# A change to a kernel

A Trainium2 kernel in Tile for eight cores. Each change is traced through the code before it is run; then its result is given, and at the end why.

## The inputs

From the reference program:

~~~python
D_MODEL = 1024
BATCH = 1
SEQ = 1024
DEPTH = 1
MEM_LEN = 256
CONV_CH = D_MODEL
CONV_K = 31
DIFF_HEADS = D_MODEL // 128
DIFF_HEAD_DIM = 64
DIFF_V_DIM = 2 * DIFF_HEAD_DIM
DIFF_WIDTH = DIFF_HEADS * DIFF_V_DIM
X_HEADS = 4
X_HEAD_DIM = D_MODEL // X_HEADS
X_WIDTH = X_HEADS * X_HEAD_DIM
N_BRANCH = 3
Q_BLOCK = 128
IN_SIZES = (
    2 * CONV_CH,
    CONV_CH,
    DIFF_WIDTH,
    DIFF_WIDTH,
    DIFF_WIDTH,
    DIFF_WIDTH,
    X_WIDTH,
    X_WIDTH,
    N_BRANCH * D_MODEL,
)
IN_COLS = sum(IN_SIZES)
IN_SPLITS = tuple(int(c) for c in np.cumsum(IN_SIZES)[:-1])
kernel_name = "hybrid_conformer_diffattn_memxattn_gated"
_drawn_inputs = setup_float32
def setup_float32(seed: int = 0) -> dict:
    key = jax.random.key(0)
    ks = jax.random.split(key, 24)
    f32 = jnp.float32
    L, D = DEPTH, D_MODEL
    def nrm(k, shape, scale):
        return jax.random.normal(k, shape, f32) * scale
    def gain(k, shape):
        return 1.0 + 0.05 * jax.random.normal(k, shape, f32)
    return {
        "x": jax.random.normal(ks[0], (BATCH, SEQ, D), f32),
        "mem": jax.random.normal(ks[1], (BATCH, MEM_LEN, D), f32),
        "norm_g": gain(ks[2], (L, D)),
        "mem_norm_g": gain(ks[3], (L, D)),
        "w_in": nrm(ks[4], (L, D, IN_COLS), D ** -0.5),
        "conv_dw": nrm(ks[5], (L, CONV_K, CONV_CH), CONV_K ** -0.5),
        "conv_dw_b": nrm(ks[6], (L, CONV_CH), 0.02),
        "conv_ln_g": gain(ks[7], (L, CONV_CH)),
        "conv_ln_b": nrm(ks[8], (L, CONV_CH), 0.02),
        "w_conv_proj": nrm(ks[9], (L, CONV_CH, D), CONV_CH ** -0.5),
        "diff_qn_g": gain(ks[10], (L, DIFF_HEAD_DIM)),
        "diff_kn_g": gain(ks[11], (L, DIFF_HEAD_DIM)),
        "lambda_q1": nrm(ks[12], (L, DIFF_HEAD_DIM), 0.1),
        "lambda_k1": nrm(ks[13], (L, DIFF_HEAD_DIM), 0.1),
        "lambda_q2": nrm(ks[14], (L, DIFF_HEAD_DIM), 0.1),
        "lambda_k2": nrm(ks[15], (L, DIFF_HEAD_DIM), 0.1),
        "diff_subln_g": gain(ks[16], (L, DIFF_V_DIM)),
        "w_diff_proj": nrm(ks[17], (L, DIFF_WIDTH, D), DIFF_WIDTH ** -0.5),
        "w_mem_kv": nrm(ks[18], (L, D, 2 * X_WIDTH), D ** -0.5),
        "x_qn_g": gain(ks[19], (L, X_HEAD_DIM)),
        "x_kn_g": gain(ks[20], (L, X_HEAD_DIM)),
        "w_x_proj": nrm(ks[21], (L, X_WIDTH, D), X_WIDTH ** -0.5),
        "w_out": nrm(ks[22], (L, D, D), D ** -0.5),
    }
def setup_float32(seed=0):
    import zlib
    import numpy as np
    out = dict(_drawn_inputs(seed))
    spreads = {}
    factors = {'mem_norm_g': 8.0,
     'conv_dw_b': 7.5,
     'conv_ln_g': 15.86,
     'conv_ln_b': 41.654,
     'diff_qn_g': 4.55,
     'diff_kn_g': 4.884,
     'lambda_q1': 3.276,
     'lambda_q2': 200.0,
     'diff_subln_g': 13.503,
     'x_qn_g': 8.0,
     'x_kn_g': 8.0}
    for name, (base, spread) in spreads.items():
        noise = np.random.default_rng([zlib.crc32(name.encode()), seed]).standard_normal(out[name].shape)
        drawn = base * np.exp(spread * noise) if base else spread * noise
        out[name] = __import__('jax').numpy.asarray(drawn.astype(out[name].dtype))
    for name, factor in factors.items():
        out[name] = (out[name] * factor).astype(out[name].dtype)
    return out
def setup_inputs():
    return {k: jnp.asarray(v).astype(jnp.bfloat16) for k, v in setup_float32(0).items()}
~~~

## The kernel

This version passes the check below.

~~~python
import numpy as np
import concourse.bass as bass
from concourse import mybir
from concourse.libnrt import PhysicalAddress, get_dma_mask_from_physical, logical_to_physical_core_id
BF = mybir.dt.bfloat16
F32 = mybir.dt.float32
H16 = mybir.dt.float16
AF = mybir.ActivationFunctionType
OP = mybir.AluOpType
AX = mybir.AxisListType
G8 = ("core_a", "core_b", "hbm")
GROUPS = [list(range(8))]
SET_N = "natural_log_exp_and_others"
SET_S = "silu_and_others"
SET_E = "exp_and_others"
def input_shard_spec():
    return {
        "conv_dw": (None, None, G8),
        "conv_dw_b": (None, G8),
    }
def gather_and_store(tc, cc, sems, oall, oact, store):
    for arm in tc.SwitchCoreId([mybir.EngineType.Pool, mybir.EngineType.SP], n=256):
        rank = arm.logical % 8
        phys = [logical_to_physical_core_id(arm.logical - rank + i, arm.node_id_4 & 1, trn_type="TRN2")
                for i in range(8)]
        pa = PhysicalAddress.from_phys(phys[0])
        masks = [get_dma_mask_from_physical(p, phys[0]) for p in phys]
        for n, sem in enumerate(sems):
            cc.remote_dma(oall[:, 1 - n // 2, n % 2, rank], oact[:, 1 - n // 2, n % 2], remote_sem=sem, pid=pa.pnc, routing_id=pa.rid,
                          dma_engine_mask=masks[rank])
        if rank == 0:
            for n, sem in enumerate(sems):
                cc.wait_inc(sem, sum(m.bit_count() for m in masks), acquire=[oall[:, 1 - n // 2, n % 2]])
                store(n)
def kernel(tc, ins, outs):
    nc = tc.nc
    out = outs[0]
    ds = bass.ds
    slopes = nc.inline_tensor(
        np.repeat((2.0 ** -np.arange(1, 9)).astype(np.float32)[:, None], 128, 1), name="slopes"
    )
    with (
        tc.sbuf_pool(name="persist", bufs=1) as P,
        tc.sbuf_pool(name="work", bufs=2) as W,
        tc.psum_pool(name="psum", bufs=1) as PS,
        tc.manual_schedule(),
    ):
        def mm(dt=F32):
            return PS.tile([128, 512] if dt == F32 else [128, 1024], dt, name="mm", tag="mm", bufs=3)
        def big(dt=F32):
            return PS.tile([128, 1024] if dt == F32 else [128, 2048], dt, name="s", tag="s", bufs=2)
        pid = nc.sync.partition_id()
        hoff = (pid // 2) * 256
        c128 = pid * 128
        pe_half = nc.tensor.partition_id() % 2
        hT = P.tile([128, 2, 8, 8, 64], H16, name="hT", tag="hT")
        cin = P.tile([128, 8, 2, 128], BF, name="cin")
        xin = P.tile([128, 8, 2, 64], BF, name="xin")
        din = P.tile([128, 2, 8, 64], BF, name="din")
        xo = P.tile([128, 1024], BF, name="xo", tag="xo")
        xrows = ins["x"][0].rearrange("(h t) f -> h t f", h=2)
        for h in range(2):
            nc.sync.dma_start(out=xo[64 * h:64 * h + 64], in_=xrows[h, ds(pid * 64, 64)])
        memn = P.tile([128, 2, 1024], BF, name="memn", tag="e4", bufs=2)
        nc.sync.dma_start(out=memn[:], in_=ins["mem"][0].rearrange("(b p) f -> p b f", p=128))
        win = ins["w_in"][0].rearrange("(k p) c -> p k c", p=128)
        wkv = ins["w_mem_kv"][0].rearrange("(k p) c -> p k c", p=128)
        def load_w(name, src, width=128):
            t = P.tile([128, 8, width], BF, name=name, tag=f"w{width}", bufs=7 if width == 128 else 4)
            nc.sync.dma_start(out=t[:], in_=src)
            return t
        wxk = load_w("wxk", wkv[:, :, ds(hoff, 256)], 256)
        wxv = load_w("wxv", wkv[:, :, ds(1024 + hoff, 256)], 256)
        wb = load_w("wb", win[:, :, ds(1024 + c128, 128)])
        slope = P.tile([128, 1], F32, name="slope")
        nc.sync.dma_start(out=slope[:], in_=slopes[ds(pid, 1), :].rearrange("a p -> p a"))
        ident = P.tile([128, 128], BF, name="ident")
        nc.gpsimd.memset(ident[:], 1.0)
        nc.gpsimd.affine_select(out=ident[:], in_=ident[:], compare_op=OP.is_equal, fill=0.0, base=0,
                                pattern=[[-1, 128]], channel_multiplier=1)
        idh = P.tile([128, 128], H16, name="idh")
        nc.gpsimd.tensor_copy(idh[:], ident[:])
        eps6 = P.tile([128, 1], F32, name="eps6")
        nc.gpsimd.memset(eps6[:], 1e-6)
        eps5 = P.tile([128, 1], F32, name="eps5")
        nc.gpsimd.memset(eps5[:], 1e-5)
        vec = P.tile([128, 72], F32, name="vec")
        cols = {}
        def col(key):
            return vec[:, cols[key][0]:cols[key][0] + cols[key][1]]
        def vrows(specs, base):
            n = sum(k for _, _, k, _ in specs)
            t = P.tile([n, 128], BF, name=f"vr{base}")
            r0 = 0
            for eng, key, k, srcs in specs:
                w = 128 // len(srcs)
                for j, src in enumerate(srcs):
                    eng.dma_start(out=t[r0:r0 + k, w * j:w * j + w], in_=src)
                cols[key] = (base + r0, k)
                r0 += k
            return t, n
        def vk(key):
            return [ins[key][0].rearrange("(k p) -> k p", p=128)]
        vrA, nA = vrows([(nc.scalar, "norm_g", 8, vk("norm_g")), (nc.scalar, "mem_norm_g", 8, vk("mem_norm_g")),
                         (nc.scalar, "x_kn_g", 2, vk("x_kn_g"))], 0)
        nc.scalar.preload_act_table_set(SET_N)
        vrB, nB = vrows([(nc.scalar, "conv_dw", 31, [ins["conv_dw"][0]]), (nc.scalar, "conv_dw_b", 1, vk("conv_dw_b")),
                         (nc.gpsimd, "conv_ln_g", 8, vk("conv_ln_g")), (nc.gpsimd, "conv_ln_b", 8, vk("conv_ln_b")),
                         (nc.gpsimd, "x_qn_g", 2, vk("x_qn_g")), (nc.gpsimd, "diff_subln_g", 1, vk("diff_subln_g")),
                         (nc.gpsimd, "diff_qn_g", 1, [ins["diff_qn_g"][:]] * 2),
                         (nc.gpsimd, "diff_kn_g", 1, [ins["diff_kn_g"][:]] * 2)], nA)
        o256 = P.tile([128, 128], BF, name="o256")
        nc.gpsimd.memset(o256[:], 1.0 / 256)
        ng, mg, xkg = col("norm_g"), col("mem_norm_g"), col("x_kn_g")
        def rstd(dst, src, scale, eps):
            nc.scalar.activation(dst, src, AF.Ln, bias=eps[:], scale=scale)
            nc.scalar.activation(dst, dst, AF.Exp, scale=-0.5)
        with tc.collective(
            replica_groups=GROUPS,
            shared_outs=[hT[:], cin[:], xin[:], din[:]],
            sems=7,
            stream="main",
        ) as cc:
            sems = list(cc.sems)
            def bcast(dst, src, cc=cc, sems=sems, **pat):
                s = sems.pop(0)
                inc = cc.remote_dma_broadcast_einops(dst, src, remote_sem=s, **pat)
                cc.wait_inc(s, inc, acquire=[dst])
            pv = mm(BF)
            nc.tensor.transpose(pv[:, 0:nA], vrA[:], ident[0:nA, 0:nA])
            nc.vector.tensor_copy(vec[:, 0:nA], pv[:, 0:nA])
            junk = P.tile([128, 1024], BF, name="junk", tag="vn")
            ss = P.tile([128, 1], F32, name="ss")
            xh = P.tile([128, 1024], H16, name="xh", tag="xh")
            hs = P.tile([128, 2, 8, 64], H16, name="hs", tag="hs")
            nc.vector.tensor_tensor_reduce(junk[:], xo[:], xo[:], 1.0, 0.0, OP.mult, OP.add, ss[:])
            rstd(ss[:], ss[:], 1.0 / 1024, eps6)
            nc.vector.tensor_scalar(xh[:], xo[:], ss[:], None, OP.mult)
            ph = mm(H16)
            for k in range(8):
                nc.tensor.transpose(ph[:, k * 128:(k + 1) * 128], xh[:, k * 128:(k + 1) * 128], idh[:])
            phv = ph[:].rearrange("p (k h t) -> p k h t", k=8, h=2)
            for h in range(2):
                nc.vector.tensor_tensor(hs[:, h], phv[:, :, h], ng.unsqueeze(2).broadcast_to([128, 8, 64]), OP.mult)
                bcast(hT[:, h], hs[:, h], repeat="R p k t -> S p R k t")
            hown = P.tile([128, 8, 2, 64], H16, name="hown")
            for h in range(2):
                nc.gpsimd.tensor_copy(hown[:, :, h], hs[:, h])
            hown = hown[:].rearrange("p k h t -> p k (h t)")
            wa = P.tile([128, 8, 128], BF, name="wa", tag="w128", bufs=7)
            nc.vector.memset(wa[:, 0, 0:1], 0.0)
            nc.sync.dma_start(out=wa[:], in_=win[:, :, ds(c128, 128)])
            wcg = load_w("wcg", win[:, :, ds(2048 + c128, 128)])
            wdg = load_w("wdg", win[:, :, ds(6144 + c128, 128)])
            wxg = load_w("wxg", win[:, :, ds(8192 + hoff, 256)], 256)
            wq = load_w("wq", win[:, :, ds(3072 + c128, 128)])
            wk = load_w("wk", win[:, :, ds(4096 + c128, 128)])
            wv = load_w("wv", win[:, :, ds(5120 + c128, 128)])
            wxq = load_w("wxq", win[:, :, ds(7168 + hoff, 256)], 256)
            xo2 = P.tile([128, 2, 512], BF, name="xo2", tag="xo")
            for h in range(2):
                for q in range(2):
                    nc.sync.dma_start(out=xo2[64 * q:64 * q + 64, h],
                                      in_=xrows[h, ds(pid * 64, 64), q * 512:q * 512 + 512])
            def load_big(src, n, tag="wbig", bufs=6):
                t = P.tile([128, 8, 512], BF, name="wbig", tag=tag, bufs=bufs)
                nc.sync.dma_start(out=t[:], in_=src[:, :, n * 512:(n + 1) * 512])
                return t
            wm = [[load_big(win[:, :, 9216 + 1024 * i:10240 + 1024 * i], n) for n in range(2)] for i in range(3)]
            wov = ins["w_out"][0].rearrange("(k p) c -> p k c", p=128)
            mh = P.tile([128, 2, 1024], H16, name="mh", tag="e4", bufs=2)
            mT = P.tile([128, 8, 256], H16, name="mT", tag="e4", bufs=2)
            mss = P.tile([128, 2], F32, name="mss")
            junk2 = P.tile([128, 1024], BF, name="junk2", tag="kT")
            for b in range(2):
                nc.scalar.activation(junk2[:], memn[:, b], AF.Square, accum_out=mss[:, b:b + 1])
            rstd(mss[:], mss[:], 1.0 / 1024, eps6)
            pm = big(H16)
            for b in range(2):
                nc.vector.tensor_scalar(mh[:, b], memn[:, b], mss[:, b:b + 1], None, OP.mult)
            for k in range(8):
                for b in range(2):
                    nc.tensor.transpose(pm[:, k * 256 + b * 128:k * 256 + (b + 1) * 128],
                                        mh[:, b, k * 128:(k + 1) * 128], idh[:])
            for k in range(8):
                src = pm[:, k * 256:(k + 1) * 256]
                if k % 2:
                    nc.vector.tensor_scalar(mT[:, k], src, mg[:, k:k + 1], None, OP.mult)
                else:
                    nc.scalar.activation(mT[:, k], src, AF.Copy, scale=mg[:, k:k + 1])
            xkT = P.tile([128, 2, 256], H16, name="xkT")
            xvn = P.tile([128, 2, 256], BF, name="xvn")
            xkr = W.tile([128, 512], F32, name="xkr", tag="sb")
            def mem_k():
                pk = mm()
                for d in range(2):
                    for k in range(8):
                        nc.tensor.matmul(pk[:, d * 256:(d + 1) * 256], lhsT=wxk[:, k, d * 128:(d + 1) * 128],
                                         rhs=mT[:, k], start=k == 0, stop=k == 7)
                nc.vector.tensor_copy(xkr[:], pk[:])
            def mem_v():
                pvv = mm()
                for b in range(2):
                    for k in range(8):
                        nc.tensor.matmul(pvv[:, b * 256:(b + 1) * 256], lhsT=mT[:, k, b * 128:(b + 1) * 128],
                                         rhs=wxv[:, k], start=k == 0, stop=k == 7)
                nc.vector.tensor_copy(xvn[:].rearrange("p a b -> p (a b)"), pvv[:])
            pv2 = mm(BF)
            nc.tensor.transpose(pv2[:, 0:nB], vrB[:], ident[0:nB, 0:nB])
            nc.vector.tensor_copy(vec[:, nA:nA + nB], pv2[:, 0:nB])
            cb, lng, lnb, kg = col("conv_dw_b"), col("conv_ln_g"), col("conv_ln_b"), col("diff_kn_g")
            xqg = P.tile([128, 2], F32, name="xqg")
            sg, qg = P.tile([128, 1], F32, name="sg"), P.tile([128, 1], F32, name="qg")
            dwb = P.tile([128, 31], F32, name="dwb")
            cb2 = P.tile([128, 2], F32, name="cb2")
            for rr_ in range(2):
                for cc_ in range(2):
                    nc.vector.tensor_copy(cb2[64 * cc_:64 * cc_ + 64, rr_:rr_ + 1], cb[64 * rr_:64 * rr_ + 64, :])
            nc.vector.tensor_scalar(dwb[:], col("conv_dw"), 0.5, None, OP.mult)
            nc.vector.tensor_scalar(qg[:], col("diff_qn_g"), -0.125, None, OP.mult)
            nc.vector.tensor_scalar(xqg[:], col("x_qn_g"), 1.0 / 16, None, OP.mult)
            nc.vector.tensor_scalar(sg[:], col("diff_subln_g"), 0.8, None, OP.mult)
            u = P.tile([128, 30 + 1024], BF, name="u")
            nc.gpsimd.memset(u[:, 0:30], 0.0)
            bo = P.tile([128, 128], BF, name="bo")
            nc.gpsimd.memset(bo[:], 0.0)
            nc.gpsimd.memset(bo[0:64, 0:64], 1.0 / 64)
            nc.gpsimd.memset(bo[64:128, 64:128], 1.0 / 64)
            mhalf = P.tile([128, 8], F32, name="mhalf")
            nc.gpsimd.memset(mhalf[:], -0.5)
            o1k = P.tile([128, 128], BF, name="o1k")
            nc.gpsimd.memset(o1k[:], 1.0 / 1024)
            lam4 = P.tile([128, 4, 64], BF, name="lam4")
            for i, nm in enumerate(("lambda_q1", "lambda_k1", "lambda_q2", "lambda_k2")):
                nc.gpsimd.dma_start(out=lam4[:, i], in_=ins[nm][0].partition_broadcast(128))
            diagw = P.tile([128, 32, 128], BF, name="diagw", tag="diagw")
            for k in range(31):
                nc.gpsimd.tensor_scalar(diagw[:, k], ident[:], dwb[:, k:k + 1], 1.0, OP.mult, OP.mult)
            biasT = P.tile([128, 1024], F32, name="biasT")
            nc.gpsimd.iota(biasT[:], pattern=[[-1, 1024]], base=896, channel_multiplier=1,
                           allow_small_or_imprecise_dtypes=True)
            nc.gpsimd.tensor_scalar(biasT[:], biasT[:], slope[:], 0.0, OP.mult, OP.add)
            nc.gpsimd.affine_select(out=biasT[:], in_=biasT[:], compare_op=OP.is_ge, fill=1e30, base=896,
                                    pattern=[[-1, 1024]], channel_multiplier=1)
            wp = {}
            wo = [load_w(f"wo{n}", wov[:, :, n * 256:(n + 1) * 256], 256) for n in range(4)]
            for key, n in (("w_diff_proj", 0), ("w_x_proj", 0), ("w_x_proj", 1), ("w_conv_proj", 0), ("w_conv_proj", 1),
                           ("w_diff_proj", 1)):
                wp[key, n] = load_big(ins[key][0].rearrange("(k p) c -> p k c", p=128), n,
                                      *(("diagw", 1) if (key, n) == ("w_diff_proj", 0) else ()))
            def proj(w, h, ps):
                for k in range(8):
                    nc.tensor.matmul(ps, lhsT=w[:, k], rhs=hT[:, h, :, k, :], start=k == 0, stop=k == 7)
                return ps
            nc.scalar.preload_act_table_set(SET_S)
            cpk = P.tile([128, 8, 2, 128], BF, name="cpk")
            cpv = cpk[:].rearrange("p s c (h t) -> p s c h t", h=2)
            dgs = P.tile([128, 1024], BF, name="dgs")
            xgs = P.tile([128, 2, 512], BF, name="xgs")
            ths = []
            for h in range(2):
                ps = proj(wb, h, mm()[:])
                th = W.tile([128, 512], BF, name="th", tag="g", bufs=2)
                nc.scalar.activation(th[:], ps, AF.Tanh, scale=0.5)
                ths.append(th)
                (mem_k, mem_v)[h]()
            for h in range(2):
                ps = proj(wa, h, mm()[:])
                nc.vector.scalar_tensor_tensor(u[:, 30 + h * 512:30 + (h + 1) * 512], ths[h][:], 1.0, ps, OP.add, OP.mult)
            for h in range(2):
                ps = proj(wcg, h, mm()[:])
                nc.scalar.activation(cpv[:, :, 1, h, :], ps.rearrange("p (s t) -> p s t", s=8), AF.Silu)
            for h in range(2):
                ps = proj(wdg, h, mm()[:])
                nc.scalar.activation(dgs[:, h * 512:(h + 1) * 512], ps, AF.Silu)
            def xproj(w, d, ps, k0=0, k1=8):
                for k in range(k0, k1):
                    nc.tensor.matmul(ps, lhsT=w[:, k, d * 128:(d + 1) * 128],
                                     rhs=hT[:, ds(pe_half, 1), :, k, :].rearrange("p a r t -> p (a r) t"),
                                     start=k == 0, stop=k == 7)
                return ps
            for d in range(2):
                ps = xproj(wxg, d, mm()[:])
                nc.scalar.activation(xgs[:, d], ps, AF.Silu)
            nc.scalar.preload_act_table_set(SET_N)
            xqT = P.tile([128, 2, 512], H16, name="xqT", tag="xqT")
            xqp = {}
            def xq_part(d):
                xqp[d] = xproj(wxq, d, mm()[:])
                sq = W.tile([128, 512], BF, name="sq")
                nc.scalar.activation(sq[:], xqp[d], AF.Square)
                xqp["sq", d] = sq
            def xq_norm(part):
                if part == 0:
                    xqp["pn"] = PS.tile([128, 512], F32, name="po", tag="po", bufs=1)
                    for d in range(2):
                        nc.tensor.matmul(xqp["pn"][:], lhsT=o256[:], rhs=xqp["sq", d][:], start=d == 0, stop=d == 1)
                    xqp["rr"] = W.tile([128, 512], F32, name="rr")
                    rstd(xqp["rr"][:], xqp["pn"][:], 1.0, eps6)
                else:
                    for d in range(2):
                        nc.vector.scalar_tensor_tensor(xqT[:, d], xqp[d], xqg[:, d:d + 1], xqp["rr"][:],
                                                       OP.mult, OP.mult)
            def xk_norm(part):
                if part == 0:
                    for d in range(2):
                        sq = W.tile([128, 512], BF, name="sq")
                        nc.scalar.activation(sq[:, :256], xkr[:, d * 256:(d + 1) * 256], AF.Square)
                        xqp["k", d] = sq
                elif part == 1:
                    xqp["kn"] = PS.tile([128, 512], F32, name="po", tag="po", bufs=1)
                    for d in range(2):
                        nc.tensor.matmul(xqp["kn"][:, :256], lhsT=o256[:], rhs=xqp["k", d][:, :256],
                                         start=d == 0, stop=d == 1)
                    rr = W.tile([128, 512], F32, name="rr")
                    rstd(rr[:, :256], xqp["kn"][:, :256], 1.0, eps6)
                    for d in range(2):
                        nc.vector.scalar_tensor_tensor(xkT[:, d], xkr[:, d * 256:(d + 1) * 256], xkg[:, d:d + 1],
                                                       rr[:, :256], OP.mult, OP.mult)
            xact = P.tile([128, 8, 2, 64], BF, name="xact", tag="hs")
            pT = P.tile([128, 2, 512], BF, name="pT", tag="pT")
            mst = {}
            def mem_S(b2):
                ps = mm()
                mx = W.tile([128, 2], F32, name="mx")
                l = W.tile([128, 2], F32, name="l")
                r = W.tile([128, 2], F32, name="r")
                pe = W.tile([128, 2, 256], BF, name="pe")
                pd = W.tile([128, 2, 128], BF, name="pd")
                for bb in range(2):
                    b = 2 * b2 + bb
                    for d in range(2):
                        nc.tensor.matmul(ps[:, bb * 256:(bb + 1) * 256], lhsT=xqT[:, d, b * 128:(b + 1) * 128],
                                         rhs=xkT[:, d], start=d == 0, stop=d == 1)
                nc.vector.tensor_reduce(mx[:], ps[:].rearrange("p (a b) -> p a b", a=2), AX.X, OP.max, negate=True)
                for bb in range(2):
                    nc.scalar.activation(pe[:, bb], ps[:, bb * 256:(bb + 1) * 256], AF.Exp,
                                         bias=mx[:, bb:bb + 1], accum_out=l[:, bb:bb + 1])
                nc.vector.reciprocal(r[:], l[:])
                for bb in range(2):
                    nc.vector.tensor_scalar(pd[:, bb], ident[:], r[:, bb:bb + 1], None, OP.mult)
                mst[b2] = (pe, pd)
            def mem_P(b2):
                pe, pd = mst[b2]
                pt = mm()
                for bb in range(2):
                    for kb in range(2):
                        nc.tensor.matmul(pt[:, kb * 256 + bb * 128:kb * 256 + (bb + 1) * 128],
                                         lhsT=pe[:, bb, kb * 128:(kb + 1) * 128], rhs=pd[:, bb],
                                         start=True, stop=True)
                nc.scalar.activation(pT[:, :, b2 * 256:(b2 + 1) * 256],
                                     pt[:].rearrange("p (a b) -> p a b", a=2), AF.Copy)
            def mem_V():
                for d in range(2):
                    ps = mm()
                    for kb in range(2):
                        nc.tensor.matmul(ps[:], lhsT=xvn[:, kb, d * 128:(d + 1) * 128], rhs=pT[:, kb],
                                         start=kb == 0, stop=kb == 1)
                    nc.vector.tensor_tensor(xact[:, :, d, :], ps[:].rearrange("p (s t) -> p s t", s=8),
                                            xgs[:, d].rearrange("p (s t) -> p s t", s=8), OP.mult)
                bcast(xin[:], xact[:], rearrange="R p S d t -> S p R d t")
                x_gather()
            xiv = P.tile([128, 8, 128], BF, name="xiv", tag="pT")
            def x_gather():
                for h in range(2):
                    nc.gpsimd.tensor_copy(
                        xiv[:].rearrange("p (j d) (h t) -> p j d h t", d=2, h=2)[:, :, :, h],
                        xin[:].rearrange("p (j h) d t -> p j h d t", h=2)[:, :, h])
            xk_norm(0)
            xq_part(0)
            xq_part(1)
            pc = [big() for _ in range(2)]
            hooks = {1: [lambda: xk_norm(1)], 4: [lambda: xq_norm(0), lambda: xq_norm(1)],
                     20: [lambda: mem_S(0)], 23: [lambda: mem_S(1)]}
            for k in range(31):
                for f in hooks.get(k, []):
                    f()
                for hc in range(2):
                    for ht in range(2):
                        ch, tp = slice(64 * hc, 64 * hc + 64), slice(64 * ht, 64 * ht + 64)
                        nc.tensor.matmul(pc[hc][tp, 0:512], lhsT=diagw[ch, k, ch],
                                         rhs=u[ch, ht * 512 + k:ht * 512 + k + 512],
                                         start=k == 0, stop=k == 30)
            for hc in range(2):
                for ht in range(2):
                    ch, tp = slice(64 * hc, 64 * hc + 64), slice(64 * ht, 64 * ht + 64)
                    src = pc[hc][tp, 0:512].rearrange("p (s t) -> p s t", s=8)
                    if hc == 0:
                        nc.scalar.activation(cpv[ch, :, 0, ht, :], src, AF.Identity, bias=cb2[tp, hc:hc + 1])
                    else:
                        nc.vector.tensor_scalar(cpv[ch, :, 0, ht, :], src, cb2[tp, hc:hc + 1], None, OP.add)
            bcast(cin[:], cpk[:], rearrange="R p S c t -> S p R c t")
            lj = P.tile([128, 64], F32, name="lj")
            ld = P.tile([128, 2], F32, name="ld")
            for i in range(2):
                nc.vector.tensor_tensor_reduce(lj[:], lam4[:, 2 * i], lam4[:, 2 * i + 1], 1.0, 0.0, OP.mult, OP.add,
                                               ld[:, i:i + 1])
            nc.scalar.activation(ld[:], ld[:], AF.Exp)
            nlam = P.tile([128, 1], F32, name="nlam")
            nc.vector.tensor_tensor(nlam[:], ld[:, 1:2], ld[:, 0:1], OP.subtract)
            nc.vector.tensor_scalar(nlam[:], nlam[:], -0.2, None, OP.add)
            kT = P.tile([128, 1024], H16, name="kT", tag="kT")
            qT = P.tile([128, 1024], H16, name="qT", tag="qT")
            vn = P.tile([128, 8, 128], BF, name="vn", tag="vn")
            sqs = {}
            def qk_a(w, h, ps):
                proj(w, h, ps)
                sq = W.tile([128, 512], BF, name="sq")
                nc.scalar.activation(sq[:], ps, AF.Square)
                return sq
            def qk_b(isq, h, ps, sq):
                sl = slice(h * 512, (h + 1) * 512)
                pn = PS.tile([128, 512], F32, name="po", tag="po", bufs=1)
                nc.tensor.matmul(pn[:], lhsT=bo[:], rhs=sq[:], start=True, stop=True)
                rr = W.tile([128, 512], F32, name="rr")
                rstd(rr[:], pn[:], 1.0, eps6)
                dst, g = (qT, qg[:]) if isq else (kT, kg)
                nc.vector.scalar_tensor_tensor(dst[:, sl], ps, g, rr[:], OP.mult, OP.mult)
            def v_a(hv):
                ps = proj(wv, hv, mm()[:])
                vt = W.tile([128, 512], BF, name="sq")
                nc.scalar.activation(vt[:], ps, AF.Copy)
                return vt
            def v_b(hv, vt):
                pt = mm(BF)
                for b in range(4):
                    nc.tensor.transpose(pt[:, b * 128:(b + 1) * 128], vt[:, b * 128:(b + 1) * 128], ident[:])
                nc.vector.tensor_copy(vn[:, 4 * hv:4 * hv + 4].rearrange("p a b -> p (a b)"), pt[:, 0:512])
            cact = P.tile([128, 8, 128], BF, name="cact", tag="xqT")
            c1 = P.tile([128, 8, 128], F32, name="c1", tag="e4", bufs=2)
            cq = P.tile([128, 8, 128], BF, name="cq", tag="xh")
            yt = P.tile([128, 2, 512], F32, name="yt", tag="yt")
            czg = yt[:].rearrange("p a (k t) -> p (a k) t", t=128)
            lst = P.tile([128, 3, 128], F32, name="lst")
            def ln_a():
                nc.scalar.activation(cq[:], cin[:, :, 0], AF.Square)
            def ln_b():
                ps = mm()
                for r in range(8):
                    nc.tensor.matmul(ps[:, 0:128], lhsT=o1k[:], rhs=cin[:, r, 0], start=r == 0, stop=r == 7)
                for r in range(8):
                    nc.tensor.matmul(ps[:, 128:256], lhsT=o1k[:], rhs=cq[:, r], start=r == 0, stop=r == 7)
                nc.vector.tensor_copy(lst[:, 0], ps[:, 0:128])
                nc.vector.tensor_tensor(lst[:, 1], lst[:, 0], lst[:, 0], OP.mult)
                nc.vector.tensor_tensor(lst[:, 1], ps[:, 128:256], lst[:, 1], OP.subtract)
                nc.vector.tensor_scalar(lst[:, 1], lst[:, 1], 0.0, None, OP.max)
                rstd(lst[:, 1], lst[:, 1], 1.0, eps5)
                g = nc.gpsimd
                g.tensor_tensor(c1[:], cin[:, :, 0], lst[:, 0:1].broadcast_to([128, 8, 128]), OP.subtract)
                g.tensor_tensor(c1[:], c1[:], lst[:, 1:2].broadcast_to([128, 8, 128]), OP.mult)
                g.tensor_tensor(c1[:], c1[:], lng.unsqueeze(2).broadcast_to([128, 8, 128]), OP.mult)
                g.tensor_tensor(c1[:], c1[:], lnb.unsqueeze(2).broadcast_to([128, 8, 128]), OP.add)
                g.tensor_scalar(cin[:, :, 1], cin[:, :, 1], 0.5, 0.0, OP.mult, OP.add)
                g.tensor_tensor(czg, c1[:], cin[:, :, 1], OP.mult)
            def conv_act(part):
                if part == 0:
                    nc.scalar.activation(c1[:], c1[:], AF.Tanh, scale=0.5)
                else:
                    nc.vector.scalar_tensor_tensor(cact[:], c1[:], 1.0, czg, OP.add, OP.mult)
            todo = [(wk, False, 0, lambda: big()[:, 0:512]), (wk, False, 1, lambda: big()[:, 0:512]),
                    (wq, True, 1, lambda: mm()[:]), (wq, True, 0, lambda: mm()[:])]
            extra = [lambda: mem_P(0), lambda: mem_P(1), lambda: None, lambda: None]
            prev = None
            for (w, isq, h, alloc), f in zip(todo, extra):
                ps = alloc()
                sq = qk_a(w, h, ps)
                if prev:
                    qk_b(*prev)
                prev = (isq, h, ps, sq)
                f()
            ln_a()
            qk_b(*prev)
            vt0 = v_a(0)
            ln_b()
            nc.scalar.preload_act_table_set(SET_E)
            mraw = P.tile([128, 3, 2, 512], BF, name="mraw")
            mps = {}
            def tok_mm(ps, act, w, h, part):
                for k in range(4 * part, 4 * part + 4):
                    for n in range(2):
                        nc.tensor.matmul(ps[64 * n:64 * n + 64, :], lhsT=act[:, k, 64 * h:64 * h + 64], rhs=w[n][:, k],
                                         start=k == 0, stop=k == 7)
            def merge(i, h, part):
                if part == 0:
                    mps[i, h] = mm()
                tok_mm(mps[i, h], hown, wm[i], h, part)
                if part == 1:
                    nc.scalar.activation(mraw[:, i, h], mps[i, h][:], AF.Tanh, scale=0.5)
            dact = P.tile([128, 2, 8, 64], BF, name="dact")
            ops_ = [None]
            st = {}
            SEQ = [[7], [6], [5], [4], [3, 2], [1, 0]]
            def spans(g):
                c, o = 0, []
                for b in SEQ[g]:
                    o.append((b, c, 128 * (b + 1)))
                    c += 128 * (b + 1)
                return o
            def att_S(g):
                pss = [big(), big()]
                for b, c0, nk in spans(g):
                    for c in range(0, nk, 512):
                        n = min(512, nk - c)
                        for m in range(2):
                            p = slice(64 * m, 64 * m + 64)
                            nc.tensor.matmul(pss[m][:, c0 + c:c0 + c + n], lhsT=qT[p, b * 128:(b + 1) * 128],
                                             rhs=kT[p, c:c + n], start=True, stop=True)
                st[g] = {"ps": pss}
            def att_X(g, m):
                s = st[g]
                nb = len(SEQ[g])
                if m == 0:
                    s["l"] = W.tile([128, 2, nb], F32, name="al")
                mn = W.tile([128, nb], F32, name="mn")
                sb = W.tile([128, 1024], F32, name="sb", tag="sb")
                pb = s[m] = W.tile([128, 1024], BF, name=f"pb{m}")
                for j, (b, c, nk) in enumerate(spans(g)):
                    nc.vector.tensor_tensor_reduce(sb[:, c:c + nk], s["ps"][m][:, c:c + nk], biasT[:, 1024 - nk:],
                                                   1.0, 3e38, OP.add, OP.min, mn[:, j:j + 1])
                for j, (b, c, nk) in enumerate(spans(g)):
                    nc.scalar.activation(pb[:, c:c + nk], sb[:, c:c + nk], AF.Exp, scale=-1.0, bias=mn[:, j:j + 1],
                                         accum_out=s["l"][:, m, j:j + 1])
            def att_B(g):
                s = st[g]
                nb = len(SEQ[g])
                r = W.tile([128, 2, nb], F32, name="ar")
                nc.vector.reciprocal(r[:], s["l"][:])
                nc.vector.tensor_scalar(r[:, 1], r[:, 1], nlam[:], None, OP.mult)
                a = s["a"] = W.tile([128, 1024], BF, name="t2")
                for j, (b, c, nk) in enumerate(spans(g)):
                    nc.vector.tensor_scalar(a[:, c:c + nk], s[1][:, c:c + nk], r[:, 1, j:j + 1], None, OP.mult)
                    nc.vector.scalar_tensor_tensor(a[:, c:c + nk], s[0][:, c:c + nk], r[:, 0, j:j + 1], a[:, c:c + nk],
                                                   OP.mult, OP.add)
            def att_C(g):
                a = st[g]["a"]
                pt = mm(BF)
                n = sum(b + 1 for b in SEQ[g])
                for j in range(n):
                    nc.tensor.transpose(pt[:, j * 128:(j + 1) * 128], a[:, j * 128:(j + 1) * 128], ident[:])
                aT = st[g]["aT"] = W.tile([128, 8, 128], BF, name="aT")
                nc.scalar.activation(aT[:, :n], pt[:, :128 * n].rearrange("p (j q) -> p j q", q=128), AF.Copy)
            def att_D(g):
                aT = st[g]["aT"]
                if g == 0:
                    ops_[0] = PS.tile([128, 512], F32, name="po", tag="po", bufs=1)
                if g > 3:
                    ops_[0] = big()
                po = ops_[0]
                for b, c, nk in spans(g):
                    for j in range(b + 1):
                        nc.tensor.matmul(po[:, (b % 4) * 128:(b % 4 + 1) * 128], lhsT=aT[:, c // 128 + j],
                                         rhs=vn[:, j], start=j == 0, stop=j == b)
            nst = {}
            nss = P.tile([128, 8], F32, name="nss")
            njk = P.tile([128, 128], BF, name="njk")
            osb = P.tile([128, 8, 128], BF, name="osb")
            def att_N(b0, b1, part):
                h, n = b0 // 4, (b1 - b0) * 128
                c0 = (b0 % 4) * 128
                if part == 0:
                    po = nst[b0] = ops_[0]
                    for b in range(b0, b1):
                        c = (b % 4) * 128
                        nc.scalar.activation(njk[:], po[:, c:c + 128], AF.Square, accum_out=nss[:, b:b + 1])
                    nc.vector.tensor_scalar(nss[:, b0:b1], nss[:, b0:b1], 1.0 / 128, 1e-6, OP.mult, OP.add)
                    nc.gpsimd.tensor_tensor(nss[:, b0:b1], nss[:, b0:b1], mhalf[:, b0:b1], OP.pow)
                elif part == 1:
                    po = nst[b0]
                    nc.vector.tensor_tensor(osb[:, b0:b1], po[:, c0:c0 + n].rearrange("p (b v) -> p b v", v=128),
                                            nss[:, b0:b1].unsqueeze(2).broadcast_to([128, b1 - b0, 128]), OP.mult)
                else:
                    pt = mm(BF)
                    for b in range(b0, b1):
                        c = (b - b0) * 128
                        nc.tensor.transpose(pt[:, c:c + 128], osb[:, b], ident[:])
                    s0 = (b0 % 4) * 2
                    s1 = s0 + n // 64
                    nc.vector.scalar_tensor_tensor(
                        dact[:, h, s0:s1, :], pt[:, 0:n].rearrange("p (s t) -> p s t", t=64), sg[:],
                        dgs[:, b0 * 128:b1 * 128].rearrange("p (s t) -> p s t", t=64), OP.mult, OP.mult)
            def d_send(h):
                bcast(din[:, h], dact[:, h], rearrange="R p S t -> S p R t")
            acts = {"w_conv_proj": cact, "w_x_proj": xiv, "w_diff_proj": None}
            pps = {}
            yb = P.tile([128, 2, 512], BF, name="yb", tag="kT")
            yd = W.tile([128, 2, 512], F32, name="yd", tag="sb")
            ya = P.tile([128, 2, 512], F32, name="ya", tag="e4", bufs=2)
            def pproj(key, h, part):
                if part == 0:
                    pps[key, h] = mm()
                ps, w = pps[key, h], [wp[key, n] for n in range(2)]
                if key == "w_diff_proj":
                    for k in range(4 * part, 4 * part + 4):
                        for n in range(2):
                            nc.tensor.matmul(ps[64 * n:64 * n + 64, :], lhsT=din[:, h, k], rhs=w[n][:, k],
                                             start=k == 0, stop=k == 7)
                else:
                    tok_mm(ps, acts[key], w, h, part)
                if part == 0:
                    return
                if key == "w_x_proj":
                    gated(ya[:, h], 2, h, ps[:])
                elif key == "w_conv_proj":
                    gated(yt[:, h], 0, h, ps[:])
                    nc.gpsimd.tensor_tensor(ya[:, h], ya[:, h], yt[:, h], OP.add)
                else:
                    for e in range(2):
                        c = slice(256 * e, 256 * e + 256)
                        nc.vector.scalar_tensor_tensor(yd[:, h, c], mraw[:, 1, h, c], 1.0, ps[:, c], OP.add, OP.mult)
                        nc.vector.tensor_tensor(yb[:, h, c], ya[:, h, c], yd[:, h, c], OP.add)
            def gated(dst, i, h, src):
                nc.vector.scalar_tensor_tensor(dst, mraw[:, i, h], 1.0, src, OP.add, OP.mult)
            yT = P.tile([128, 2, 8, 64], BF, name="yT", tag="qT")
            def out_T(h):
                ytv = yT[:, h].rearrange("p (n j) t -> p j n t", n=2)
                pt = mm(BF)
                for j in range(4):
                    nc.tensor.transpose(pt[:, j * 128:(j + 1) * 128], yb[:, h, j * 128:(j + 1) * 128], ident[:])
                for e in range(2):
                    nc.scalar.activation(ytv[:, 2 * e:2 * e + 2],
                                         pt[:, 256 * e:256 * e + 256].rearrange("p (j n t) -> p j n t", j=2, n=2), AF.Copy)
            oact = P.tile([128, 2, 2, 256], BF, name="oact", tag="vn")
            def out_mm(h, e):
                ps = mm()
                for k in (0, 1, 4, 5, 2, 3, 6, 7):
                    for q in range(2):
                        nc.tensor.matmul(ps[64 * q:64 * q + 64, 0:256], lhsT=yT[:, h, k], rhs=wo[2 * q + e][:, k],
                                         start=k == 0, stop=k == 7)
                nc.vector.scalar_tensor_tensor(oact[:, h, e], ps[:, 0:256], 0.5, xo2[:, h, e * 256:e * 256 + 256],
                                               OP.mult, OP.add)
            L = lambda f, *a: (lambda: f(*a))
            def merge_q(i, n):
                return [L(merge, i, n, part) for part in range(2)]
            att_S(0)
            vt1 = v_a(1)
            mem_V()
            M = [[merge_q(a, n) for n in range(2)] for a in range(3)]
            X = [[L(pproj, "w_x_proj", n, part) for part in range(2)] for n in range(2)]
            C = [[L(pproj, "w_conv_proj", n, part) for part in range(2)] for n in range(2)]
            fill = {
                (0, "m"): [L(v_b, 0, vt0)], (0, 0): [L(v_b, 1, vt1)] + M[0][0],
                (1, 0): M[0][1], (1, 1): M[1][0][:1],
                (2, 0): M[1][0][1:], (2, 1): M[1][1][:1],
                (3, 0): [L(conv_act, 0)] + M[1][1][1:], (3, 1): [L(conv_act, 1)] + M[2][1],
                (4, 0): M[2][0], (4, 1): X[1][:1],
            }
            for i in range(5):
                att_X(i, 0)
                for f in fill.get((i, "m"), []):
                    f()
                att_X(i, 1)
                for f in fill.get((i, 0), []):
                    f()
                if i > 1:
                    att_C(i - 2)
                att_S(i + 1)
                if i > 0:
                    att_B(i - 1)
                for f in fill.get((i, 1), []):
                    f()
                if i > 1:
                    att_D(i - 2)
            att_X(5, 0)
            att_X(5, 1)
            X[1][1]()
            att_C(3)
            att_B(4)
            X[0][0]()
            att_D(3)
            att_N(4, 8, 0)
            att_B(5)
            att_C(4)
            X[0][1]()
            att_N(4, 8, 1)
            att_D(4)
            att_N(2, 4, 0)
            att_C(5)
            att_N(4, 8, 2)
            d_send(1)
            C[1][0]()
            att_D(5)
            att_N(0, 2, 0)
            att_N(2, 4, 1)
            att_N(2, 4, 2)
            C[1][1]()
            att_N(0, 2, 1)
            att_N(0, 2, 2)
            d_send(0)
            C[0][0]()
            C[0][1]()
            for h in (1, 0):
                pproj("w_diff_proj", h, 0)
                pproj("w_diff_proj", h, 1)
                out_T(h)
                for e in range(2):
                    out_mm(h, e)
        oall = P.tile([128, 2, 2, 8, 256], BF, name="oall", tag="hT")
        outv = out[0].rearrange("(h r t) f -> h t r f", h=2, r=8)
        with tc.collective(replica_groups=GROUPS, shared_outs=[oall[:]], sems=4, stream="outs") as cc2:
            sems2 = list(cc2.sems)
            def store(n):
                h, e = 1 - n // 2, n % 2
                for q in range(2):
                    c = q * 512 + e * 256
                    nc.sync.dma_start(out=outv[h, :, :, c:c + 256], in_=oall[64 * q:64 * q + 64, h, e])
            gather_and_store(tc, cc2, sems2, oall, oact, store)
~~~

## The check

Each version is built for the chip and then run in the instruction-level simulator with its race detector on. The run must end, and the outputs must be finite and agree with the reference within bounds. A version can fail by a data race, a semaphore race, a deadlock, NaN or inf, wrong values, a read of memory that it has not written, or a refusal by the build. The simulator fills memory that was never written with NaN and refuses most reads of bytes that still belong to an earlier tile. Tile gives a tile its slot at its first write; tiles of one tag take their slots in the order in which the code first writes them, while other ready work may be reordered; a deadlock over slots is found when the kernel is built.

## Change 1, to the kernel above

~~~diff
--- before.py
+++ after.py
@@ -226,8 +226,6 @@
             nc.gpsimd.memset(bo[:], 0.0)
             nc.gpsimd.memset(bo[0:64, 0:64], 1.0 / 64)
             nc.gpsimd.memset(bo[64:128, 64:128], 1.0 / 64)
-            mhalf = P.tile([128, 8], F32, name="mhalf")
-            nc.gpsimd.memset(mhalf[:], -0.5)
             o1k = P.tile([128, 128], BF, name="o1k")
             nc.gpsimd.memset(o1k[:], 1.0 / 1024)
             lam4 = P.tile([128, 4, 64], BF, name="lam4")
@@ -526,25 +524,41 @@
                 r = W.tile([128, 2, nb], F32, name="ar")
                 nc.vector.reciprocal(r[:], s["l"][:])
                 nc.vector.tensor_scalar(r[:, 1], r[:, 1], nlam[:], None, OP.mult)
+                if g > 3:
+                    dg = s["dg"] = W.tile([128, 2, nb, 128], BF, name="dg", tag="pe")
+                    for m in range(2):
+                        for j in range(nb):
+                            nc.vector.tensor_scalar(dg[:, m, j], ident[:], r[:, m, j:j + 1], None, OP.mult)
+                    return
                 a = s["a"] = W.tile([128, 1024], BF, name="t2")
                 for j, (b, c, nk) in enumerate(spans(g)):
                     nc.vector.tensor_scalar(a[:, c:c + nk], s[1][:, c:c + nk], r[:, 1, j:j + 1], None, OP.mult)
                     nc.vector.scalar_tensor_tensor(a[:, c:c + nk], s[0][:, c:c + nk], r[:, 0, j:j + 1], a[:, c:c + nk],
                                                    OP.mult, OP.add)
             def att_C(g):
-                a = st[g]["a"]
-                pt = mm(BF)
                 n = sum(b + 1 for b in SEQ[g])
-                for j in range(n):
-                    nc.tensor.transpose(pt[:, j * 128:(j + 1) * 128], a[:, j * 128:(j + 1) * 128], ident[:])
+                if g > 3:
+                    pt = big()
+                    for j, (b, c, nk) in enumerate(spans(g)):
+                        for k in range(c, c + nk, 128):
+                            for m in range(2):
+                                nc.tensor.matmul(pt[:, k:k + 128], lhsT=st[g][m][:, k:k + 128],
+                                                 rhs=st[g]["dg"][:, m, j], start=m == 0, stop=m == 1)
+                else:
+                    a = st[g]["a"]
+                    pt = mm(BF)
+                    for j in range(n):
+                        nc.tensor.transpose(pt[:, j * 128:(j + 1) * 128], a[:, j * 128:(j + 1) * 128], ident[:])
                 aT = st[g]["aT"] = W.tile([128, 8, 128], BF, name="aT")
                 nc.scalar.activation(aT[:, :n], pt[:, :128 * n].rearrange("p (j q) -> p j q", q=128), AF.Copy)
             def att_D(g):
                 aT = st[g]["aT"]
                 if g == 0:
                     ops_[0] = PS.tile([128, 512], F32, name="po", tag="po", bufs=1)
-                if g > 3:
-                    ops_[0] = big()
+                if g == 4:
+                    ops_[0] = mm()
+                if g == 5:
+                    ops_[0] = PS.tile([128, 512], F32, name="po", tag="po", bufs=1)
                 po = ops_[0]
                 for b, c, nk in spans(g):
                     for j in range(b + 1):
@@ -562,8 +576,7 @@
                     for b in range(b0, b1):
                         c = (b % 4) * 128
                         nc.scalar.activation(njk[:], po[:, c:c + 128], AF.Square, accum_out=nss[:, b:b + 1])
-                    nc.vector.tensor_scalar(nss[:, b0:b1], nss[:, b0:b1], 1.0 / 128, 1e-6, OP.mult, OP.add)
-                    nc.gpsimd.tensor_tensor(nss[:, b0:b1], nss[:, b0:b1], mhalf[:, b0:b1], OP.pow)
+                    rstd(nss[:, b0:b1], nss[:, b0:b1], 1.0 / 128, eps6)
                 elif part == 1:
                     po = nst[b0]
                     nc.vector.tensor_tensor(osb[:, b0:b1], po[:, c0:c0 + n].rearrange("p (b v) -> p b v", v=128),
@@ -596,8 +609,8 @@
                                              start=k == 0, stop=k == 7)
                 else:
                     tok_mm(ps, acts[key], w, h, part)
-                if part == 0:
-                    return
+            def pgate(key, h):
+                ps = pps[key, h]
                 if key == "w_x_proj":
                     gated(ya[:, h], 2, h, ps[:])
                 elif key == "w_conv_proj":
@@ -663,34 +676,41 @@
             att_X(5, 0)
             att_X(5, 1)
             X[1][1]()
+            att_B(4)
+            att_B(5)
+            pgate("w_x_proj", 1)
             att_C(3)
-            att_B(4)
             X[0][0]()
             att_D(3)
+            nc.scalar.preload_act_table_set(SET_N)
             att_N(4, 8, 0)
-            att_B(5)
             att_C(4)
+            att_C(5)
             X[0][1]()
+            att_D(4)
             att_N(4, 8, 1)
-            att_D(4)
             att_N(2, 4, 0)
-            att_C(5)
+            att_D(5)
+            att_N(0, 2, 0)
+            pgate("w_x_proj", 0)
+            C[1][0]()
             att_N(4, 8, 2)
             d_send(1)
-            C[1][0]()
-            att_D(5)
-            att_N(0, 2, 0)
             att_N(2, 4, 1)
+            att_N(0, 2, 1)
             att_N(2, 4, 2)
-            C[1][1]()
-            att_N(0, 2, 1)
             att_N(0, 2, 2)
             d_send(0)
+            C[1][1]()
+            pgate("w_conv_proj", 1)
             C[0][0]()
             C[0][1]()
+            pgate("w_conv_proj", 0)
             for h in (1, 0):
                 pproj("w_diff_proj", h, 0)
                 pproj("w_diff_proj", h, 1)
+                pgate("w_diff_proj", h)
+            for h in (1, 0):
                 out_T(h)
                 for e in range(2):
                     out_mm(h, e)
~~~

### Trace

1. Hunks in order.
 - Setup: `mhalf` and its memset go.
 - `att_B`: for `g > 3` it builds `dg`, [128,2,nb,128] BF under W tag "pe", and returns without `a`.
 - `att_C`: for `g > 3` it takes a `big()` F32 tile (tag "s") and transposes and combines by matmul against `dg`.
 - `att_D`: g=4 takes `mm()`, g=5 takes a fresh "po". Both were `big()`.
 - `att_N` part 0: DVE plus Pool `pow` becomes `rstd(...)` on ACT.
 - `pproj` loses its gating, which moves to `pgate(key, h)`.
 - Tail: reordered, with `preload_act_table_set(SET_N)` added.

2. Removed name. `mhalf` was read only by `nc.gpsimd.tensor_tensor(nss..., mhalf..., OP.pow)`, and that line goes too. `eps6` is a [128,1] F32 tile memset at the start. Closed.

3. `dg` geometry. `SEQ[4]=[3,2]` and `SEQ[5]=[1,0]`, so nb=2 for both. That is 2·2·128·2 = 1024 B, the size of `pe` ([128,2,256] BF). The tag has two slots. They held pe(0) and pe(1), last read by `mem_P(0)` and `mem_P(1)` long before. dg4 and dg5 take them and no third tile follows. All 128 columns of each `dg[:, m, j]` are written by DVE before PE reads them. Closed.

4. Matmul values. Output [k,q] = Σ over rows q' of pb_m[q',k]·diag(r_m)[q',q] = pb_m[q,k]·r_m[q]; m=0 and m=1 add up. r[:,1] already carries `nlam`, so this is a transposed. For g=4, b=3 covers columns 0–511 and b=2 covers 512–895. For g=5 the spans are 0–255 and 256–383. Each 128-column output stays in one bank.
 Does `start=m == 0` on block k+128 hurt block k in the same bank? The Trainium skill's PSUM page says first_mm clears the bits over the bank, not the data. Block k is already finished with m=1 when the next start comes, so nothing is lost.

5. Precision. r is now rounded to bf16 before the product, a relative error near 2^-9, while the difference is taken in fp32 before one bf16 rounding. The old `a` rounded its r1 term to bf16 as well. The error size is the same class. The zeros of `ident` times finite r stay zero, so no NaN arises.

6. Copy out. `aT[:, :n]` reads `pt[:, :128*n]`, 896 or 384 F32 columns, all written. The tile is two banks wide, and ACT reads PSUM legally. aT has two slots: aT(4) follows aT(2), read by `att_D(2)` in the loop; aT(5) follows aT(3), read by `att_D(3)`, which precedes `att_C(5)`. Closed.

7. Tag "s", two slots. `att_S(5)` holds both until DVE has run `att_X(5,0)` and `att_X(5,1)`. pt(4) and pt(5) then take them. DVE needs nothing from `att_C(4)` to finish those reads. No tile of the tag comes later. Closed.

8. Tag "po". The old tile serves g=0..3 and is read by `att_N(4,8,0)` and `att_N(4,8,1)`. `att_D(5)`, which writes the new one, comes after both. `nst[4]` is stored before `att_D(4)` rebinds `ops_[0]`; `nst[2]` is stored after g=4 and before g=5; `nst[0]` after g=5. Columns: b=3,2 use 384 and 256, and `c0=256, n=256` matches; b=1,0 use 128 and 0. Closed.

9. Tag "mm", three slots. Sequence near the end: M[2][0], C(2), X1, C(3), X0, D(4), C1 (conv h=1), N(4,8,2), N(2,4,2), N(0,2,2), C0.
 D(4): X1 is released by `pgate("w_x_proj", 1)` ahead of it. C1: C(3) is copied out and X0 gated ahead of it. At N(4,8,2), D(4) and C1 are live, so this is the third tile.
 At N(2,4,2): `att_N(2,4,1)` has read D(4).

10. N(0,2,2) is the sharp case: does it need the slot of C1? C1's second half, `C[1][1]()`, and `pgate("w_conv_proj", 1)` both come after `att_N(0,2,2)`. If slots went strictly in rotation, the fourth tile from C1 would land on C1's slot, and PE would wait on work behind itself: a cycle. If slots come from whichever are free, N(4,8,2) has been consumed by its own `scalar_tensor_tensor`, and that slot is available with no dependence on C1.
 Slots are allocated from a free pool, and only the order of first writes within a tag is kept. Live tiles then are C1, N(2,4,2) at most and the new one: three of three. It closes under that allocator; some risk remains in it.

11. After that, C0 is allocated after C1's gate. The diff h=1 and h=0 tiles are each gated before `out_T`. At most two are live. Closed.

12. Cross-engine cycle in the new order.
 - DVE: X(5), B(4), B(5), x gate 1 (needs PE `X[1][1]`, earlier on PE), then N(4,8,1), which needs ACT's rstd.
 - ACT: copy aT3, Square and rstd for blocks 4–7, copies aT4 and aT5 (need PE, which needs dg from DVE's earlier B), then Squares on D(4) and D(5).
 - PE: `att_D(5)` waits for DVE's N(4,8,1), which waits only for ACT work already fed.
 - Every edge points backward in code order.

13. Activation tables. After SET_N, ACT runs Square, Ln, Exp and Copy. The last Tanh is in `conv_act(0)` and the merges of the loop, and the last attention Exp is `att_X(5,1)`, all earlier on ACT. The Trainium skill's ScalarE page says this set has both exp and ln, and that cheap functions are in every set. The same set earlier served Square, Copy and Identity. Closed.

14. `rstd` on `nss[:, b0:b1]`: Ln(x/128 + 1e-6), then Exp(−0.5·). This equals the old power −0.5. Each column of the slice was written by `accum_out` in the same part. Part 1 on DVE reads the slice afterwards, a tracked dependency. Part 0's ACT reads and part 1's DVE read of the bank are ordered by Tile through that tile.

15. Gating. `pgate` runs once per key and h: x 1, x 0, conv 1, conv 0, diff 1, diff 0, each after its part 1. `ya[:, h]` is written by the x gate before the conv gate adds to it. `yt[:, h]` is overwritten after `conv_act(1)` read `czg` in fill (3,1). `mraw[:,2]` is complete by fill (4,0). `yd` (tag "sb") and `yb` (tag "kT") are first written in the diff gates, after attention ended. `yT` (tag "qT") and `oact` (tag "vn") come after their predecessors' last reads: `att_S(5)` and `att_D(5)`.

16. Collectives. `d_send(1)` still precedes `d_send(0)`, and semaphores pop in the same order. Both halves of `dact[:,1]` come from `att_N(4,8,2)`; `dact[:,0]` comes from N(2,4,2), giving slots 4–7, and N(0,2,2), giving 0–3, both before `d_send(0)`. The local work that feeds either send does not read `din`.

17. Weighing. No fault was found. The riskiest new access is the `mm(BF)` of `att_N(0, 2, 2)` while C1 is half accumulated; it closes because the tile of `att_N(4, 8, 2)` was read by its `scalar_tensor_tensor` and its slot is free. A rotating allocator would make that a build deadlock, which is the main doubt. The forecast is a pass.

Verdict before the run: it passes the check (chance of passing: 75 in 100).

### Result

The version passed the check.

## Why change 1 passed

A near version deadlocked:

~~~text
concourse.bass_interp.DeadlockException: Deadlock detected!
Tile mm_1305 (needed by I-1306, InstMatmult from kernel.py::586) is waiting for a slot of tag 'mm' (without tag= or offset=, a tile's tag is its name) of pool 'psum' (bufs=3); all of that tag's slots are held by mm_1274, mm_1287, mm_1296.
If the tiles on a line above must be live at the same time, raise bufs= for their tag or give some of them another tag.
Core 0, ins I-1307, InstMatmult from kernel.py::586 deadlocked waiting for instruction I-1306, InstMatmult from kernel.py::586 to start in instruction I-1307
[cut]
~~~

From that version to this one:

~~~diff
--- before.py
+++ after.py
@@ -556,6 +556,8 @@
                 if g == 0:
                     ops_[0] = PS.tile([128, 512], F32, name="po", tag="po", bufs=1)
-                if g > 3:
+                if g == 4:
                     ops_[0] = mm()
+                if g == 5:
+                    ops_[0] = PS.tile([128, 512], F32, name="po", tag="po", bufs=1)
                 po = ops_[0]
                 for b, c, nk in spans(g):
~~~

The version holds because the attention output of g=5 does not draw on the "mm" slots: `if g == 5:` takes `tag="po"`. That single bank is free by then: its last reader, `att_N(4, 8, 1)`, stands before `att_D(5)`.

So when `att_N(4, 8, 2)` asks for `pt = mm(BF)`, only the g=4 output and the half-filled tile of `C[1][0]()` hold "mm" slots, and the third is free.

The near version used `if g > 3:` with `mm()`, so the g=5 output held that third slot. The message lists three holders, mm_1274, mm_1287 and mm_1296, and mm_1305 waiting. These are the g=4 output, the g=5 output, the conv tile and the `pt` of `att_N(4, 8, 2)`: counted from the hunk header, line 586 is the transpose of `att_N` part 2, and the gaps of 13, 9 and 9 fit with one number for each tile itself (7 matmuls, 1 multiply, 4 ACT operations; 3 matmuls, 4 ACT, 1 gate; 8 matmuls).

Their releasing reads, `att_N(2, 4, 1)`, `att_N(0, 2, 1)` and `pgate("w_conv_proj", 1)`, all come later in the code, behind the blocked transpose. The rule, that a tile waits while all `bufs=3` slots are held, is the message's own.

On a chip. No chip run of this version is shown, and a pass in the simulator leaves that open.

The trace in hindsight. The forecast was right. Steps 8 and 9 decided it: step 8 shows the "po" bank released before `att_D(5)`, and step 9 counts g=4's output and C1 live, with `att_N(4, 8, 2)` as the third of three.



Step 10 left a guess about how slots are given out ("some risk remains in it"). The pass settles that this order builds and runs; the near message speaks of slots being held, which fits allocation from free slots. Step 17 calls the tile of `att_N(0, 2, 2)` the riskiest access, whereas the near run broke two tiles of the tag earlier, at `att_N(4, 8, 2)`.

To carry over. When an accumulator is moved to another PSUM tag in a reordered tail, count at each new tile of that tag which holders have their last read later in the code; if they fill every slot and each of those reads waits on the new tile's blocked write or on work behind it, the build has a cycle.
